# A change to a kernel

A Trainium2 kernel in raw Bass. Each change is traced through the code before it is run; then its result is given, and at the end why.

## The inputs

From the reference program:

~~~python
D_MODEL = 2048
BATCH = 1
SEQ = 256
DEPTH = 1
SB_HEADS = 8
SB_HEAD_DIM = 128
SB_WIDTH = SB_HEADS * SB_HEAD_DIM
MLA_HEADS = 8
MLA_NOPE_DIM = 128
MLA_ROPE_DIM = 64
MLA_V_DIM = 128
MLA_Q_RANK = 512
MLA_KV_RANK = 256
MLA_WIDTH = MLA_HEADS * MLA_V_DIM
MLA_QK_DIM = MLA_NOPE_DIM + MLA_ROPE_DIM
MIX_WIDTH = SB_WIDTH + MLA_WIDTH
ROPE_THETA = 10000.0
Q_BLOCK = 128
IN_PROJ_WIDTH = 3 * SB_WIDTH + MLA_Q_RANK + MLA_KV_RANK + MLA_ROPE_DIM
IN_SPLITS = [SB_WIDTH, 2 * SB_WIDTH, 3 * SB_WIDTH, 3 * SB_WIDTH + MLA_Q_RANK,
             3 * SB_WIDTH + MLA_Q_RANK + MLA_KV_RANK]
PEER_HEADS = 8
PEER_N_KEYS = 128
PEER_N_EXPERTS = PEER_N_KEYS * PEER_N_KEYS
PEER_QUERY_DIM = 256
PEER_HALF = PEER_QUERY_DIM // 2
PEER_TOPK = 16
PEER_CHUNK = 128
NORM_EPS = 1e-6
kernel_name = "hymba_sba_mla_peer_adaln_block"
_drawn_inputs = setup_inputs
def setup_inputs(seed: int = 0) -> dict:
    key = jax.random.key(seed)
    ks = jax.random.split(key, 24)
    f32 = jnp.float32
    D = D_MODEL
    def nrm(k, shape, scale):
        return jax.random.normal(k, shape, f32) * scale
    def gain(k, shape):
        return 1.0 + 0.02 * jax.random.normal(k, shape, f32)
    offset = jax.random.randint(ks[2], (BATCH, 1), 0, 1024, dtype=jnp.int32)
    positions = (offset + jnp.arange(SEQ, dtype=jnp.int32)[None, :]).astype(jnp.int32)
    return {
        "x": nrm(ks[0], (BATCH, SEQ, D), 1.0),
        "c": nrm(ks[1], (BATCH, D), 1.0),
        "positions": positions,
        "w_ada": nrm(ks[3], (DEPTH, D, 6 * D), D ** -0.5),
        "b_ada": nrm(ks[4], (DEPTH, 6 * D), 0.02),
        "norm1_g": gain(ks[5], (DEPTH, D)),
        "w_in": nrm(ks[6], (DEPTH, D, IN_PROJ_WIDTH), D ** -0.5),
        "mla_q_norm_g": gain(ks[7], (DEPTH, MLA_Q_RANK)),
        "w_uq": nrm(ks[8], (DEPTH, MLA_Q_RANK, MLA_HEADS * MLA_QK_DIM), MLA_Q_RANK ** -0.5),
        "mla_kv_norm_g": gain(ks[9], (DEPTH, MLA_KV_RANK)),
        "w_ukv": nrm(ks[10], (DEPTH, MLA_KV_RANK, MLA_HEADS * (MLA_NOPE_DIM + MLA_V_DIM)), MLA_KV_RANK ** -0.5),
        "out_norm_sba_g": gain(ks[11], (DEPTH, SB_WIDTH)),
        "out_norm_mla_g": gain(ks[12], (DEPTH, MLA_WIDTH)),
        "w_o": nrm(ks[13], (DEPTH, MIX_WIDTH, D), MIX_WIDTH ** -0.5),
        "norm2_g": gain(ks[14], (DEPTH, D)),
        "w_peer_q": nrm(ks[15], (DEPTH, D, PEER_HEADS * PEER_QUERY_DIM), D ** -0.5),
        "peer_keys1": nrm(ks[16], (DEPTH, PEER_HEADS, PEER_N_KEYS, PEER_HALF), PEER_HALF ** -0.5),
        "peer_keys2": nrm(ks[17], (DEPTH, PEER_HEADS, PEER_N_KEYS, PEER_HALF), PEER_HALF ** -0.5),
        "peer_u": nrm(ks[18], (DEPTH, PEER_N_EXPERTS, D), D ** -0.5),
        "peer_v": nrm(ks[19], (DEPTH, PEER_N_EXPERTS, D), PEER_HEADS ** -0.5),
        "final_norm_g": gain(ks[20], (D,)),
    }
def setup_inputs(seed=0):
    import zlib
    import numpy as np
    out = dict(_drawn_inputs(seed))
    spreads = {}
    factors = {'norm1_g': 3.943,
     'mla_q_norm_g': 8.0,
     'mla_kv_norm_g': 4.349,
     'out_norm_sba_g': 14.246,
     'out_norm_mla_g': 14.623,
     'norm2_g': 10.403,
     'final_norm_g': 8.47}
    for name, (base, spread) in spreads.items():
        noise = np.random.default_rng([zlib.crc32(name.encode()), seed]).standard_normal(out[name].shape)
        drawn = base * np.exp(spread * noise) if base else spread * noise
        out[name] = __import__('jax').numpy.asarray(drawn.astype(out[name].dtype))
    for name, factor in factors.items():
        out[name] = (out[name] * factor).astype(out[name].dtype)
    return out
~~~

## The kernel

This version passes the check below. Parts that the changes do not touch are left out, as marked.

~~~python
import math
from contextlib import ExitStack
import numpy as np
import concourse.bass as bass
from concourse import mybir
ALU = mybir.AluOpType
ACT = mybir.ActivationFunctionType
AX = mybir.AxisListType
F32 = mybir.dt.float32
F32R = mybir.dt.float32r
I32 = mybir.dt.int32
U32 = mybir.dt.uint32
P = 128
D = 2048
KC = D // P
T = 256
TT = T // P
H = 8
QR, KVR, ROPE, HALF = 512, 256, 64, 32
NK = 128
TOPK = 16
# ... lines 22 to 26 left out
SLOTS = TT * H * TOPK
QJOBS = TT * H
QUAD = 32
QUADS = P // QUAD
GROUPS = TOPK // QUADS
KB = 1024
HALF_SLOTS = SLOTS // TT
HALF_GROUPS = HALF_SLOTS // QUADS
ALL_GROUPS = SLOTS // QUADS
# ... lines 36 to 41 left out
def build(nc, x, c, positions, w_ada, b_ada, norm1_g, w_in, mla_q_norm_g, w_uq, mla_kv_norm_g,
# ... lines 43 to 125 left out
    iota16 = small("iota16", [P, TOPK])
# ... lines 127 to 136 left out
    expert = small("expert", [P, TT * H, TOPK], U32)
    gate = small("gate", [P, QJOBS, TOPK])
    gate_sum = small("gate_sum", [P, TT * H])
    hidden = small("hidden", [P, 4, TOPK])
    hidden_half = small("hidden_half", [P, 4, TOPK])
    kept = small("kept", [P, 2, TOPK])
    sparse = small("sparse", [P, TOPK], U32)
    halves = small("halves", [P, TT, 2, H, TOPK])
# ... lines 145 to 147 left out
    expert_rows = small("expert_rows", [P, QJOBS, GROUPS, QUADS], U32)
    weight_rows = small("weight_rows", [P, 2, GROUPS, QUADS])
    tk_v = small("tk_v", [P, 3, TOPK])
    tk_i = small("tk_i", [P, 3, TOPK], U32)
    tk_ab = small("tk_ab", [P, 2, TOPK], U32)
    tk_f = small("tk_f", [P, 2, TOPK])
    tk_at = small("tk_at", [P, 2, TOPK])
    diag = [small(f"diag{b}", [P, QUAD]) for b in range(TOPK)]
# ... lines 156 to 158 left out
    oh = ps[:, 5, :].rearrange("p (s r) -> p s r", r=TOPK)
# ... lines 160 to 191 left out
        def wait(self, eng, n=None):
# ... lines 193 to 195 left out
    ring_loaded = [[nc_sem(f"ring{s}_{half}_half_loaded") for half in ("first", "second")] for s in range(2)]
# ... lines 197 to 358 left out
    first_landed = [nc_sem(f"ada_first{b}_landed") for b in range(len(ada_first))]
    opened_loaded = [[nc_sem(f"opened{k}_{b}_loaded") for b in range(2)] for k in range(len(OPENING))]
    def first_load(eng, i):
        j, kc = divmod(i, KC)
        use, b = divmod(i, len(ada_first))
        if use:
            eng.wait_ge(first_steps, i - len(ada_first) + 1)
        eng.dma_start(ada_first[b][:, :, :], opening_view[:, kc, 0:2, 512 * j:512 * j + 512]).then_inc(first_landed[b], 16)
    def first_step(j, kc):
        i = KC * j + kc
        use, b = divmod(i, len(ada_first))
        nc.vector.wait_ge(first_landed[b], 16 * (use + 1))
        a, piece = first_acc[j % 2][:, :, :], ada_first[b][:, :, :]
        if kc == 0:
            if j >= 2:
                nc.vector.wait_ge(first_columns, j - 1)
            nc.vector.tensor_scalar(a, piece, cact[:, kc:kc + 1], None, ALU.mult).then_inc(first_steps, 1)
        else:
            nc.vector.wait_ge(first_steps, i)
            nc.vector.scalar_tensor_tensor(out=a, in0=piece, scalar=cact[:, kc:kc + 1], in1=a,
                                           op0=ALU.mult, op1=ALU.add).then_inc(first_steps, 1)
    def first_bank(j):
        return ps[:, 7 - j % 2, :]
    def summed_columns(j):
        nc.tensor.wait_ge(first_steps, KC * (j + 1))
        for s in range(2):
            for b in range(4):
                o = KC * s + 4 * j + b
                ins = nc.tensor.matmul(first_bank(j)[:, o:o + 1], first_acc[j % 2][:, s, P * b:P * b + P], ones[:, 0:1],
                                       start=(s == 0 and b == 0), stop=True, skip_group_check=True)
        ins.then_inc(first_columns, 1)
    def opened_read_through(eng, j, k):
        if j == 3:
            full(eng, f"{OPENING[k]}_1")
        else:
            eng.wait_ge(opened_read, len(OPENING) * j + k + 1)
    WIDTH = {name: width for name, _, width in IN_ITEMS}
    COL = {name: col for name, col, _ in IN_ITEMS}
    ADA_IN, ADA_OUT = 71, 86
    ada_after = {c: (37 + (c - 4) * 11 // 18, 37 + (c - 3) * 11 // 18) for c in range(4, 22)}
    ada_after.update({c: (48 + (c - 25) * 11 // 15, 48 + (c - 24) * 11 // 15) for c in range(25, 40)})
    JOBS = 2 * H
    neg_abs, log_term, decay_ready, log_weight, weight_exp, weights_ready = map(
        nc_sem, ("neg_abs", "log_term", "decay_ready", "log_weight", "weight_exp", "weights_ready"))
    row_max, row_exp, probs_ready, squares_ready, squares_summed, x2_loaded = map(
        nc_sem, ("row_max", "row_exp", "probs_ready", "squares_ready", "squares_summed", "x2_loaded"))
    SCALED, DECAY, WEIGHT = 0, 1, 2
    PROB, PROBT = 0, 1
    def diagonals(ap):
        return ap.rearrange("p (b n) -> p b n", n=P)[:, 0:3:2, :]
    def steps(k, *stages):
        return [(s, k - lag) for lag, s in stages if 0 <= k - lag < JOBS]
    grp_norm, x2_mixed, x2_part, x2_squared, x2_norm, xs2_act, xs2_vec = map(
        nc_sem, ("grp_norm", "x2_mixed", "x2_part", "x2_squared", "x2_norm", "xs2_act", "xs2_vec"))
    mix_high, mix_low = nc_sem("mix_high"), nc_sem("mix_low")
    a2_ready, keys_loaded = map(nc_sem, ("a2_ready", "keys_loaded"))
    def h2_evict(eng, u):
        bank = full(eng, f"h2T{u}")
        for k in range(2):
            ch = 2 * u + k
            if eng is nc.scalar:
                ins = nc.scalar.activation(h2T[:, ch, :], bank[:, T * k:T * k + T], ACT.Identity,
                                           bias=modc[:, SH2 + ch:SH2 + ch + 1], scale=a2c[:, ch:ch + 1])
            else:
                ins = nc.vector.tensor_scalar(h2T[:, ch, :], bank[:, T * k:T * k + T], a2c[:, ch:ch + 1],
                                              modc[:, SH2 + ch:SH2 + ch + 1], ALU.mult, ALU.add)
        empty(ins, f"h2T{u}")
    u_landed = [nc_sem(f"u_rows{b}_landed") for b in range(len(u_rows))]
    v_landed = [nc_sem(f"v_rows{b}_landed") for b in range(len(v_rows))]
    dense_landed = [nc_sem(f"dense_rows{b}_landed") for b in range(2)]
    first_dense_landed = nc_sem("first_dense_rows_landed")
    spare_landed = [nc_sem(f"spare_rows{b}_landed") for b in range(len(spare_rows))]
    tail_landed = nc_sem("tail_rows_landed")
    groups_used = nc_sem("v_row_groups_used")
    experts_ready, experts_spread, shifted, exponents, gates_ready, dots, activated, weighted, weights_spread, diagonal, summed, ident32_ready, halves_joined = map(
        nc_sem, ("experts_ready", "experts_spread", "shifted", "exponents", "gates_ready", "dots", "activated", "weighted",
                 "weights_spread", "diagonal", "summed", "ident32_ready", "halves_joined"))
    one_hots, row_hots, dense_used, dense_summed, dense_taken, dense_added = map(
        nc_sem, ("one_hots", "row_hots", "dense_used", "dense_summed", "dense_taken", "dense_added"))
    y_taken, y_added, y_squared, y_var, y_std, y_rstd, y_done, out_stored = map(
# ... lines 439 to 461 stand in the diff
            return TAIL_FREE + (n - TAIL) // 4
        ahead = AHEAD[(n >= SPARE[0][0]) + (n >= SPARE[0][1])]
        key = max(TAIL_FREE if n >= TAIL else 0, group_order(n // QUADS) + n % QUADS - ahead)
        return max(key, group_order(row_before[n] // QUADS) + 2) if row_before[n] is not None else key
    def diagonal_key(g):
        q, m = divmod(g, GROUPS)
        if q == QJOBS - 1:
            return QUADS * g + 8
        return max(26 if q == 0 else TOPK * (q + 1) + 5 + m, group_order(g - GROUPS) + 2 if g >= GROUPS else 0)
# ... lines 471 to 483 stand in the diff
    row_slots = [[] for _ in row_places]
    row_home, row_before = {}, {}
    for n in list(range(TAIL)) + list(range(TAIL + 4, LAST)):
        if TAIL + 4 <= n < TAIL + 6:
            b = len(v_rows) + n - TAIL - 4
        else:
            open_now = list(range(len(v_rows))) + [len(v_rows) + k for k, (first, end) in enumerate(SPARE) if first <= n < end]
            b = min(open_now, key=lambda b: row_slots[b][-1] if row_slots[b] else -1)
        row_home[n], row_before[n] = (b, len(row_slots[b])), row_slots[b][-1] if row_slots[b] else None
        row_slots[b].append(n)
    u_places = list(zip(u_rows + spare_rows[2:], u_landed + spare_landed[2:]))
    u_slots = [[] for _ in u_places]
    u_home, u_before = [], []
    for n in range(SLOTS):
        open_now = list(range(len(u_rows))) + [len(u_rows) + k for k, (first, end) in enumerate(U_SPARE) if first <= n < end]
        b = min(open_now, key=lambda b: u_slots[b][-1] if u_slots[b] else -1)
        u_home.append((b, len(u_slots[b])))
        u_before.append(u_slots[b][-1] if u_slots[b] else None)
        u_slots[b].append(n)
    def last_before_tail(b):
        return [n for n in row_slots[b] if n < TAIL][-1]
    def v_slot(n):
        if n >= LAST:
            b = n - LAST
            return u_rows[b], u_landed[b], 16 * (len(u_slots[b]) + 1)
        if TAIL <= n < TAIL + 4:
            return tail_rows[n - TAIL], tail_landed, 64
        b, use = row_home[n]
        return (*row_places[b], 16 * (use + 1))
    def group_used(eng, g):
        eng.wait_ge(groups_used, g + 1)
    def tile_of(i):
        return (i + 16) % 28 if i < 28 else i
    def weight_tile(tile):
        k = (tile >= WEIGHT_TILES[1]) + (tile >= WEIGHT_TILES[2])
        return dense_weight[k][:, tile - WEIGHT_TILES[k], :]
    def dense_place(s):
        if s < 3:
            return dense_rows[2 + s], first_dense_landed, 2
        b, use = (s - 3) % 2, (s - 3) // 2
        return dense_rows[b], dense_landed[b], use
    def dense_rows_used(eng, s):
        if s < DENSE:
            full(eng, f"S{s}")
        else:
            eng.wait_ge(dense_used, s - DENSE + 1)
    def dense_arrived(s):
        rows, landed, use = dense_place(s)
        nc.tensor.wait_ge(landed, 16 * (use + 1))
        return rows
    with nc.Block() as block:
        @block.sync
        def _(sp):
            for k, vecs in enumerate((VA, VB)):
                for v, r, n in vecs:
                    sp.dma_start(vrow[r:r + n, k, :], v[0].rearrange("(r q) -> r q", q=P)).then_inc(vec_loaded, 16)
            for i in range(4):
                first_load(sp, i)
            sp.dma_start(xs[:, :, :], x_view).then_inc(x_loaded, 16)
            for i in range(4, KC):
                first_load(sp, i)
            def open_item(k, name, j):
                w = opened[j % 2][k][:, :].rearrange("p (kc n) -> p kc n", kc=4)
                if j == 1 and k == 0:
                    full(sp, "xT7")
                if j >= 2:
                    opened_read_through(sp, j - 2, k)
                sp.dma_start(w[:, :, 0:WIDTH[name]], win_view[:, 4 * j:4 * j + 4, COL[name]:COL[name] + WIDTH[name]])\
                    .then_inc(opened_loaded[k][j % 2], 16)
            for j in range(4):
                for k, name in enumerate(OPENING):
                    open_item(k, name, j)
                    if j < 3:
                        for i in range(3 * k, 3 * k + 3):
                            first_load(sp, KC * (j + 1) + i)
                if j < 3:
                    for i in range(9, KC):
                        first_load(sp, KC * (j + 1) + i)
            for name, col, width in IN_ITEMS[3:]:
                if name == IN_ITEMS[4][0]:
# ... lines 564 to 586 left out
            for s in range(2 * DENSE):
# ... lines 588 to 592 left out
                if DENSE <= s < DENSE + 2:
                    group_used(sp, last_before_tail(len(v_rows) + (s - 3) % 2) // QUADS)
# ... lines 595 to 602 left out
        def _(pool):
# ... lines 604 to 625 left out
            st_.add(nc.gpsimd.iota(iota16[:, :], [[1, TOPK]], base=0, channel_multiplier=0,
# ... lines 627 to 649 left out
            def gather_u(n):
                b, use = u_home[n]
                buf, landed = u_places[b]
                if n % TOPK == 0:
                    pool.wait_ge(experts_ready, n // TOPK + 1)
# ... lines 655 to 662 left out
                gather(expert[:, n // TOPK, n % TOPK:n % TOPK + 1], buf, landed, peer_u[0])
            def gather_v(n):
# ... lines 665 to 668 left out
                q, m, c = n // TOPK, n // QUADS % GROUPS, n % QUADS
# ... lines 670 to 676 left out
                elif row_before[n] is not None:
                    group_used(pool, row_before[n] // QUADS)
# ... lines 679 to 690 left out
        def _(pe):
# ... lines 692 to 733 left out
            for n, (name, _, width) in enumerate(IN_ITEMS[3:]):
                banks = [take(pe, f"{name}_{i}") for i in range(2)]
                for m in range(PAIRS):
# ... lines 737 to 740 left out
                    for part, mine in ((w.high, (hT_high, hT_low)), (w.low, (hT_high,))):
                        for k in range(2):
                            ch = 2 * m + k
                            for h in mine:
                                first, last = ch == 0 and part is w.high and h is hT_high, ch == KC - 1 and part is w.low
                                if name[0] == "v":
                                    for t in range(TT):
                                        ins = nc.tensor.matmul(banks[t][:, 0:width], h[:, ch, P * t:P * t + P], w.of(part, k),
                                                               start=first, stop=last)
                                        if last:
                                            fill(ins, f"{name}_{t}")
                                else:
                                    for b in range(4):
                                        ins = nc.tensor.matmul(banks[b // 2][:, T * (b % 2):T * (b % 2) + T],
                                                               w.of(part, k, P * b, P), h[:, ch, :],
                                                               start=first and b % 2 == 0, stop=last, skip_group_check=True)
# ... lines 757 to 975 left out
            def row_group(g):
# ... lines 977 to 979 left out
                for n in range(QUADS * g, QUADS * g + QUADS):
                    _, landed, count = v_slot(n)
                    pe.wait_ge(landed, count)
                pe.wait_ge(diagonal, QUADS * (g + 1))
                first, last = g % HALF_GROUPS == 0, g % HALF_GROUPS == HALF_GROUPS - 1
                for k in range(4):
                    if g == HALF_GROUPS:
                        pe.wait_ge(y_taken, k + 1)
                    for c in range(QUADS):
                        rows, n = slice(QUAD * c, QUAD * c + QUAD), QUADS * g + c
                        ins = nc.tensor.matmul(ps[rows, k, :], diag[n % len(diag)][:, :], v_slot(n)[0][:, 512 * k:512 * k + 512],
                                               start=first, stop=last)
# ... lines 992 to 1040 left out
            for n in range(SLOTS + 40):
# ... lines 1042 to 1045 left out
                if n == G2_KEY:
                    pe.wait_ge(experts_ready, QJOBS)
# ... lines 1048 to 1059 left out
        def _(act):
# ... lines 1061 to 1168 left out
            def first(j):
# ... lines 1170 to 1200 left out
            for k in range(JOBS + 6):
                for stage, j in steps(k, (5, head_out), (3, second), (0, scaled_scores), (1, first)):
# ... lines 1203 to 1232 left out
                        gate_rows_out()
                    if n and m in (0, 1):
                        if n == 1 and m == 0:
                            act.wait_ge(grp_norm, 3)
                        first_group(n - 1, m)
                    if n and m in (6, 7):
                        square(2 * n - 2 + m - 6)
                    if n == 3 and m in (5, 6):
                        first_group(3, m - 5)
            for u in range(4):
                b = full(act, f"kT{u}")
                empty(nc.scalar.copy(kT[:, 4 * u:4 * u + 4, :].rearrange("p h n -> p (h n)"), b), f"kT{u}")
            square(6)
            square(7)
            act.wait_ge(x2_norm, 1)
            nc.scalar.activation(st[:, 2:4], st[:, 2:4], ACT.Sqrt).then_inc(x2_norm, 1)
            act.wait_ge(x2_norm, 3)
            for c in range(2):
                cols = slice(1024 * c, 1024 * c + 1024)
                nc.scalar.activation(xs2[:, 0, cols], x2[:, 0, cols], ACT.Copy, scale=st[:, 2:3]).then_inc(xs2_act, 1)
            act.wait_ge(a2_ready, 1)
            for u in range(0, 8, 2):
                h2_evict(nc.scalar, u)
            def query(u):
                b = full(act, f"p{u}")
                if u >= 2:
                    full(act, f"sc{u - 2}")
                empty(nc.scalar.copy(pq[:, u % 2, :, :].rearrange("p s t -> p (s t)"), b), f"p{u}")
            def scores_out(u):
                b = full(act, f"sc{u}")
                empty(nc.scalar.copy(s_all[:, :, 2 * u:2 * u + 2, :], b.rearrange("p (s t n) -> p t s n", s=2, t=TT)), f"sc{u}")
            def token_rows_out(u):
                t, c = u // 4, u % 4
                empty(nc.scalar.copy(h2[:, t, 512 * c:512 * c + 512], full(act, f"h2_{u}")), f"h2_{u}")
            def exponent(q):
                act.wait_ge(shifted, q + 1)
                g = gate[:, q, :]
                nc.scalar.activation(g, g, ACT.Exp, accum_out=gate_sum[:, q:q + 1]).then_inc(exponents, 1)
            def gelu(q):
                if q < HALVED:
                    act.wait_ge(dots, TOPK * (q + 1))
                else:
                    act.wait_ge(halves_joined, q + 1 - HALVED)
                d = hidden[:, q % 4, :]
                nc.scalar.activation(d, d, ACT.Gelu).then_inc(activated, 1)
            def last_gelu(m):
                act.wait_ge(halves_joined, QJOBS - HALVED + m)
                d = hidden[:, (QJOBS - 1) % 4, QUADS * m:QUADS * m + QUADS]
                nc.scalar.activation(d, d, ACT.Gelu).then_inc(activated, 1)
            def square(t, c):
                act.wait_ge(y_added, 4 * t + c + 1)
                if c:
                    act.wait_ge(y_squared, 4 * t + c)
                nc.scalar.activation(scaled[t][:, 512 * c:512 * c + 512], x2[:, t, 512 * c:512 * c + 512], ACT.Square,
                                     accum_out=st[:, 8 + 4 * t + c:9 + 4 * t + c]).then_inc(y_squared, 1)
            def std(t):
                act.wait_ge(y_var, t + 1)
                nc.scalar.activation(st[:, 2 + t:3 + t], st[:, 2 + t:3 + t], ACT.Sqrt).then_inc(y_std, 1)
            def spread(dst, src):
                for c in range(QUADS):
                    for i in range(QUADS):
                        ins = nc.scalar.copy(dst[QUAD * i:QUAD * i + QUAD, :, c], src[QUAD * c:QUAD * c + QUAD, i:TOPK:QUADS])
                return ins
            def spread_experts(q):
                act.wait_ge(experts_ready, q + 1)
                spread(expert_rows[:, q, :, :], expert[:, q, :]).then_inc(experts_spread, 1)
            for u in range(H):
                if u == 4:
                    for k in range(4, 8):
                        token_rows_out(k)
                query(u)
                if u == 0:
                    token_rows_out(0)
                scores_out(u)
                if u == 0:
                    for k in range(1, 4):
                        token_rows_out(k)
                if u == 4:
                    exponent(0)
                    exponent(1)
# ... lines 1313 to 1323 stand in the diff
            def last_spread(m):
                q = QJOBS - 1
                act.wait_ge(weighted, q + 1 + m)
                for c in range(QUADS):
                    for i in range(QUADS):
                        ins = nc.scalar.copy(weight_rows[QUAD * i:QUAD * i + QUAD, q % 2, m, c:c + 1],
                                             kept[QUAD * c:QUAD * c + QUAD, q % 2, QUADS * m + i:QUADS * m + i + 1])
                ins.then_inc(weights_spread, 1)
            def diagonals_of(g):
                q, m = divmod(g, GROUPS)
                if g == 0:
                    act.wait_ge(ident32_ready, 1)
                if m == 0 or q == QJOBS - 1:
                    act.wait_ge(weights_spread, q + 1 + (m if q == QJOBS - 1 else 0))
                if g >= GROUPS:
                    group_used(act, g - GROUPS)
                for c in range(QUADS):
                    nc.scalar.activation(diag[(QUADS * g + c) % len(diag)][:, :], ident32[:, :], ACT.Copy,
                                         scale=weight_rows[:, q % 2, m, c:c + 1]).then_inc(diagonal, 1)
            def tile_out(i):
                empty(nc.scalar.activation(weight_tile(tile_of(i)), full(act, f"S{i}")[:, 0:T], ACT.Gelu), f"S{i}")
            def row_hot(i):
                t, b = divmod(i, BATCHES)
                if i >= 2:
                    full(act, f"dw{(i - 2) // BATCHES}_{(i - 2) % BATCHES}")
                hot = low_hot[i % 2]
                if b == 0:
                    copied(act, f"slots{t}")
                for k in range(BATCH):
                    ins = nc.scalar.activation(hot[:, k, :], iota128[:, :], ACT.Abs, scale=-1.0,
                                               bias=slot_rows[:, 1, BATCH * b + k:BATCH * b + k + 1])
                act_steps.add(ins)
                act_steps.wait(act)
                nc.scalar.activation(hot[:, :, :], hot[:, :, :].bitcast(F32), ACT.Relu, scale=-1.0, bias=1.0).then_inc(row_hots, 1)
            def slots_out(t):
                bank = full(act, f"slots{t}")
                if t:
                    act.wait_ge(one_hots, BATCHES)
                    act.wait_ge(row_hots, BATCHES)
                else:
                    act.wait_ge(experts_ready, QJOBS)
                ins = nc.scalar.copy(slot_rows[:, :, :].rearrange("p k t -> p (k t)"), bank[:, 0:3 * P])
# ... lines 1366 to 1372 stand in the diff
                if n % TOPK == 0 and TOPK < n < SLOTS:
                    gelu(n // TOPK - 1)
                if n == 26 or n % TOPK == 4 and 2 * TOPK < n < SLOTS:
                    spread_weights(n // TOPK - 1)
                for m in range(GROUPS):
                    if n == TAIL + QUADS * (m + 1):
                        last_gelu(m)
                    if n == TAIL + QUADS * (m + 1) + 3:
                        last_spread(m)
                for g in due(diagonal_key, ALL_GROUPS, n):
                    diagonals_of(g)
                for i in due(tile_key, DENSE, n - 1):
                    tile_out(i)
                if n == G2_KEY + 1:
                    act.wait_ge(dots, u_slots[len(u_rows)][-1] + 1)
                    for g in range(4):
                        empty(nc.scalar.copy(g2b[:, 512 * g:512 * g + 512], full(act, f"g2b{g}")), f"g2b{g}")
                if n == piece_key(DENSE - 1) + 7:
                    for g in range(4):
                        empty(nc.scalar.copy(fgb[g // 2][:, 512 * (g % 2):512 * (g % 2) + 512], full(act, f"fg{g}")), f"fg{g}")
                for t in range(TT):
                    if n == batch_key(BATCHES * t) - 1:
                        slots_out(t)
                for i in due(batch_key, TT * BATCHES, n):
                    row_hot(i)
            nc.scalar.preload_act_table_set("sqrt_and_others")
            for t in range(TT):
                if t == 0:
                    act.wait_ge(dense_added, TT * 4)
                for c in range(4):
                    square(t, c)
                std(t)
        @block.vector
        def _(dve):
            v = vec_steps
            def step(ins):
                v.add(ins)
                v.wait(dve)
            full(dve, "vecA")
            empty(nc.vector.tensor_copy(vcA[:, :], ps[:, unit["vecA"][0], 0:P]), "vecA")
            full(dve, "vecB")
            empty(nc.vector.tensor_copy(vcB[:, :], ps[:, unit["vecB"][0], 0:54]), "vecB")
            dve.wait_ge(silu_exp, 1)
            step(nc.vector.tensor_scalar_add(cact[:, :], cact[:, :], 1.0))
            step(nc.vector.reciprocal(cact[:, :], cact[:, :]))
            nc.vector.tensor_tensor(cact[:, :], cact[:, :], vcB[:, 0:KC], ALU.mult).then_inc(cact_ready, 1)
            dve.wait_ge(cact_ready, 1)
            for kc in range(7):
                first_step(0, kc)
            dve.wait_ge(row_var, 1)
            nc.vector.tensor_scalar(st[:, 2:4], st[:, 0:2], 1.0 / D, EPS, ALU.mult, ALU.add).then_inc(row_var, 1)
            dve.wait_ge(row_std, 1)
            nc.vector.reciprocal(st[:, 2:4], st[:, 2:4]).then_inc(row_rstd, 1)
            for kc in range(7, 10):
                first_step(0, kc)
            dve.wait_ge(const_ready, 2)
            dve.wait_ge(pos_loaded, 16)
            step(nc.vector.tensor_copy(st[:, 8:10], posi[:, :]))
            for t in range(TT):
                v.add(nc.vector.tensor_scalar(trig[:, 1, HALF * t:HALF * t + HALF], trig[:, 0, 0:HALF],
                                              st[:, 8 + t:9 + t], None, ALU.mult))
            v.wait(dve)
            MAGIC = 1.5 * 2 ** 23
            C1, C2 = 6.28125, 0.0019350051879882812
            C3 = float(2 * math.pi - C1 - C2)
            for r, turn, shift in ((2, 0.0, 0.0), (3, 0.25, math.pi / 2)):
                step(nc.vector.tensor_scalar(trig[:, 4, :], trig[:, 1, :], 1 / (2 * math.pi), turn, ALU.mult, ALU.add))
                step(nc.vector.tensor_scalar(trig[:, 4, :], trig[:, 4, :], MAGIC, None, ALU.add))
                step(nc.vector.tensor_scalar(trig[:, 4, :], trig[:, 4, :], MAGIC, None, ALU.subtract))
                src = trig[:, 1, :]
                for part in (C1, C2, C3):
                    step(nc.vector.scalar_tensor_tensor(out=trig[:, r, :], in0=trig[:, 4, :], scalar=-part,
                                                        in1=src, op0=ALU.mult, op1=ALU.add))
                    src = trig[:, r, :]
                step(nc.vector.tensor_scalar(trig[:, r, :], trig[:, r, :], shift, 3.1415925, ALU.add, ALU.min))
                ins = nc.vector.tensor_scalar(trig[:, r, :], trig[:, r, :], -3.1415925, None, ALU.max)
                if r == 2:
                    step(ins)
            ins.then_inc(trig_arg, 1)
            for kc in range(10, KC):
# ... lines 1453 to 1692 left out
            def top16(part, values, places, src, again):
                first, second = ((values[:, k:k + 8], places[:, k:k + 8]) for k in (0, 8))
                if part == 0:
                    nc.vector.max(first[0], src)
                elif part == 1:
                    nc.vector.max_index(first[1], first[0], src)
                    nc.vector.match_replace(again, first[0], src, -3e38)
# ... lines 1700 to 1704 left out
            def candidates():
                nc.vector.tensor_tensor(cand[:, 0, :].rearrange("p (a b) -> p a b", b=TOPK),
                                        tk_v[:, 0, :].unsqueeze(2).broadcast_to([P, TOPK, TOPK]),
                                        tk_v[:, 1, :].unsqueeze(1).broadcast_to([P, TOPK, TOPK]), ALU.add)
# ... lines 1709 to 1717 left out
            def match():
                nc.vector.tensor_tensor(oh[:, :, :], iota16[:, :].unsqueeze(1).broadcast_to([P, 2 * TOPK, TOPK]),
                                        tk_f[:, :, :].rearrange("p s k -> p (s k)").unsqueeze(2).broadcast_to([P, 2 * TOPK, TOPK]),
                                        ALU.is_equal)
                fence()
            def pick():
                m = oh[:, :, :].rearrange("p (s k) r -> p s k r", s=2)
                nc.vector.tensor_tensor(m, m, tk_at[:, :, :].unsqueeze(2).broadcast_to([P, 2, TOPK, TOPK]), ALU.mult)
# ... lines 1726 to 1746 left out
            def dot(n):
                b, use = u_home[n]
                rows, landed = u_places[b]
                q, k = divmod(n, TOPK)
# ... lines 1751 to 1764 left out
                some = QUADS if q == QJOBS - 1 else TOPK
# ... lines 1766 to 1783 left out
            def last_weights(m):
                q, some = QJOBS - 1, slice(QUADS * m, QUADS * m + QUADS)
# ... lines 1786 to 1861 left out
            def serve(n):
                q, k = divmod(n, TOPK)
# ... lines 1864 to 1867 left out
                for job in range(1, QJOBS):
                    first, slots = retrieval_slots(job)
                    if 0 <= n - first < slots:
                        for part in range(RETRIEVAL * (n - first) // slots, RETRIEVAL * (n - first + 1) // slots):
                            retrieve(part, job)
                    if n == max(first + slots + 1, 31 + job):
# ... lines 1874 to 1876 left out
                if n == 24 or 1 < q < QJOBS and k == 2:
                    weights(q - 1)
                for m in range(GROUPS):
                    if n == TAIL + QUADS * (m + 1) + 1:
# ... lines 1881 to 1935 left out
~~~

## The check

Each version is built for the chip and then run in the instruction-level simulator with its race detector on. The run must end, and the outputs must be finite and agree with the reference within bounds. A version can fail by a data race, a semaphore race, a deadlock, NaN or inf, wrong values, a read of memory that it has not written, or a refusal by the build. The simulator fills memory that was never written with NaN and refuses most reads of bytes that still belong to an earlier tile.

## Change 1, to the kernel above

~~~diff
--- before.py
+++ after.py
@@ -439,23 +439,24 @@
         nc_sem, ("y_taken", "y_added", "y_squared", "y_var", "y_std", "y_rstd", "y_done", "out_stored"))
     LAST = SLOTS - len(u_rows)
     HALVED = 6
-    LEAD, LAG = 31, 20
+    LEAD, LAG = 39, 20
     HOT_KEY, HOT_END = 107, 168
-    LEAD_GROUPS, LAG_GROUPS = (HOT_KEY - LEAD) // QUADS, (HOT_END - LAG) // QUADS
+    LEAD_GROUPS, LAG_GROUPS = 13, (HOT_END - LAG) // QUADS
     TAIL = SLOTS - TOPK
     TAIL_FREE = 254
-    SPARE = [(76, 124), (76, 124)]
+    SPARE = [(52, 116), (52, 116)]
     U_SPARE = [(104, 140), (104, SLOTS)]
     G2_KEY = 146
     AHEAD = 5, 6, 4
     def group_order(g):
-        between = HOT_KEY + (g - LEAD_GROUPS) * (HOT_END - HOT_KEY) // (LAG_GROUPS - LEAD_GROUPS)
-        return max(QUADS * g + LAG, min(QUADS * g + LEAD, between))
+        if g < LEAD_GROUPS:
+            return LEAD + g * (HOT_KEY - LEAD) // LEAD_GROUPS
+        return max(QUADS * g + LAG, HOT_KEY + (g - LEAD_GROUPS) * (HOT_END - HOT_KEY) // (LAG_GROUPS - LEAD_GROUPS))
     def gather_key(n):
         if n < 2:
-            return 24
+            return 27
         if n < len(v_rows):
-            return 31
+            return 33
         if n >= LAST:
             return SLOTS
         if TAIL <= n < TAIL + 6:
@@ -471,13 +472,14 @@
     def group_key(g):
         return max(group_order(g), diagonal_key(g))
     def tile_key(i):
-        return 22 + 2 * i
+        return 31 + 37 * i // 20
     def batch_key(i):
         return HOT_KEY + 9 * i // 5 + (3 if i >= BATCHES else 0)
     def piece_key(j):
         return 166 + 21 * j // 10
     def retrieval_slots(q):
-        return (5 * q - 5, 5) if q < H else (5 * H - 5 + 4 * (q - H), 4)
+        first = (0, 0, 12, *(27 + 16 * k // 3 for k in range(QJOBS - 2)))
+        return first[q], first[q + 1] - first[q]
     def due(key, count, n):
         return (i for i in range(count) if key(i) == n)
     row_places = list(zip(v_rows + spare_rows[:2], v_landed + spare_landed[:2]))
@@ -1313,11 +1315,6 @@
                 if u == 5:
                     spread_experts(0)
                     gelu(0)
-                if u == 6:
-                    for q in range(2, 5):
-                        exponent(q)
-                if u == 7:
-                    exponent(5)
             def spread_weights(q):
                 act.wait_ge(weighted, q + 1)
                 spread(weight_rows[:, q % 2, :, :], kept[:, q % 2, :]).then_inc(weights_spread, 1)
@@ -1366,7 +1363,7 @@
                 empty(ins, f"slots{t}")
             for n in range(1, SLOTS + 40):
                 for q in range(1, QJOBS):
-                    if n == sum(retrieval_slots(q)) and q >= 6:
+                    if n == sum(retrieval_slots(q)) and q > 1:
                         exponent(q)
                     if n == max(sum(retrieval_slots(q)), 31 + q):
                         spread_experts(q)
~~~

### Trace

1. The diff, hunk by hunk.
 - `LEAD` goes 31 to 39 and `LEAD_GROUPS` 19 to 13. `SPARE` goes (76, 124) to (52, 116). `group_order` gets a sloped first part. This moves `v_rows`/`spare_rows` homes, PE group keys, diagonal keys and the `groups_used` waits.
 - `gather_key`: 24 to 27 for n < 2, 31 to 33 for n < `len(v_rows)`.
 - `tile_key`: 22 + 2i to 31 + 37i//20 (the `S` units, `dense_weight`).
 - `retrieval_slots`: table-driven, touching when vector fills `tk_*`, `oh` (PSUM bank 5), `expert`, `gate`.
 - Scalar: exponents 2..5 leave the `u` loop, and the `n` loop takes every q > 1.

2. The retrieval table. `first` holds 3 + 14 = 17 entries, so `first[q + 1]` at q = 15 reads index 16, which is legal. Values: 0, 0, 12, 27, 32, 37, 43, 48, 53, 59, 64, 69, 75, 80, 85, 91, 96. Job 1 has slots 0..11, job 2 has 12..26, job 3 has 27..31, job 15 has 91..95. Widths are 12, 15, then 5 or 6, so `RETRIEVAL * (n - first) // slots` never divides by zero and every part runs once, jobs in order without overlap.

3. Is each exponent issued once and in order? `exponent(0)` and `exponent(1)` stay at u == 4; the removed calls were 2..5; the loop now issues q = 2 at 27, q = 3 at 32, up to q = 15 at 96. `gate` normalisation on vector is keyed `max(first + slots + 1, 31 + job)`: job 2 at 33, job 15 at 97, each after the scalar key. `range(1, SLOTS + 40)` contains all of them. The `exponents` count climbs 1..16 without a gap.

4. Could `exponent(1)` at u == 4 now block? `act.wait_ge(shifted, 2)` needs vector to be deep in job 1, up to slot 9 instead of slot 4, so dots 0..9 may precede it if the dot is served first. `gelu(0)` at u == 5 already waits `dots >= 16`, so dots 0..15 needed nothing later than `scores_out(5)`. The only new hazard is a dot among 5..9 that needs `query(5)` or `scores_out(5)`. The first-use waits of `gather_u` are left out; `token_rows_out(0..7)` are all issued by then. No printed line makes the cycle, so it remains an open risk.

5. Does pool get the expert indices in time? `gather_u(16)` waits `experts_ready` 2, finished by vector slot 11. `gather_u(32)` waits 3, finished by slot 26. Job 3 (n = 48) is ready by 31, job 15 (n = 240) by 95. Each finishes before vector's own dot of that job, so there is no self-wait. `spread_experts(q)` runs at `max(first[q + 1], 31 + q)`: 32, 33, 34, 37, 43, ..., 96. `gather_v` of job 1 (g = 4) has `group_order` 39 + 272//13 = 59, less 5; job 6 (g = 24) has 107 + 11·61//24 = 134. The spreads come first.

6. Group order. g = 0: 39; g = 1: 44; g = 12: 39 + 816//13 = 101; g = 13: `max(72, 107)` = 107; g = 36: `max(164, 165)` = 165; g = 37: 168 on both arms; afterwards 4g + 20 as before. It is monotone. `diagonal_key` of g = 4 is `max(37, 41)` = 41, of g = 16 `max(85, 103)` = 103, so `diagonal` counts also rise in order of g.

7. Does stretching the early groups let `weight_rows` be overwritten? It has two slots, `q % 2`. `spread_weights(q)` runs at 16(q + 1) + 4, before `diagonals_of` in the same n, and destroys job q − 2. For job j the last diagonal must come before 16j + 52.
 - j = 0: 26 against 52.
 - j = 1: go(3) + 2 = 56 against 68.
 - j = 2: go(7) + 2 = 77 against 84.
 - j = 3: go(11) + 2 = 96 + 2 = 98 against 100.
 - j = 4: go(15) + 2 = 112 + 2 = 114 against 116.
 - j = 5: go(19) + 2 = 124 against 132.
 - j = 8: go(31) + 2 = 154 against 180.
 All hold, two keys at the tightest. Reads and overwrite both sit on the scalar queue, which the Trainium skill's TensorE page gives as strict FIFO; the later write follows the reads through several `group_used` waits.

8. The `diag` ring. `diagonals_of(g)` reuses the tiles of g − 4 and waits `group_used(act, g - GROUPS)`. PE reaches row group g − 4 at `group_key(g - 4)`. For g − 4 = 12 that is `max(101, diagonal_key(12))`, where `diagonal_key(12)` = max(69, go(8) + 2 = 82), so 101, and scalar waits at 103. For g − 4 = 40 it is 181 against a scalar key of `max(197, 182)` = 197. No wait points forward.

9. The spare rows. At n = 52, `group_order(13)` − 6 = 101 is the earliest gather into `spare_rows[:2]`; formerly n = 76, `group_order(19)` − 6 = 101. The times match. At the end, go(29) = 107 + 16·61//24 = 147, equal to the old go(31) = 147. The `sp` wait now names a group no later than 28 (go = 145), and `last_before_tail` is computed from `row_slots`, so it follows the change. `AHEAD` indexes on `SPARE[0]`, also following. Reuse of a row waits `group_used(pool, row_before[n] // QUADS)`, keyed `group_order + 2`, above the matching `group_key` even at g = 40 (181 against 182).

10. First gathers. n < 2 at 27 and n < `len(v_rows)` at 33 precede `group_key(0)` = 39. Pool may stop at those rows, but job 0's spread is issued at u == 5, before scalar's n loop. `spread_weights(0)` at 26 still precedes the diagonals of job 0. Closed.

11. Tiles. The step is 1 or 2, so no key is skipped: i = 0 at 31, i = 20 at 68, i = 28 at 82, i = 39 at 103. Scalar drains at key + 1. With about 40 tiles the last drain, 104, precedes `slots_out(0)` at 106. The value of `DENSE` is left out; 42 tiles would put a drain at 107.

12. Does later retrieval overlap a reuse of its memory? It formerly ended at slot 66, now at 95. `oh` is bank 5; `row_group` writes banks 0..3; `slots_out(0)` and the PE line at `G2_KEY` wait `experts_ready, QJOBS`, so those two follow retrieval by semaphore. Tiles from 28 up begin draining at 83, formerly 79. If `dense_weight` shared bytes with `s_all` or `cand`, 83..95 could collide; those allocations are left out, and `tile_out` itself shows only the `S` wait. This cannot be settled from the printed lines.

13. Weighing. No printed count, index or wait fails. The riskiest traced access is the `weight_rows` overwrite at key 100, closed by `diagonal_key(15)` = 98. Open risks are a memory overlap under longer retrieval (a race) and the earlier need of dots 5..9 at u == 4 (a deadlock). The matching keys of 101 and 147 indicate consistent rescheduling. The forecast is a pass.

Verdict before the run: it passes the check (chance of passing: 67 in 100).

### Result

The version failed with a data race.

~~~text
RaceCondition: Single-core race (core 0)
WRITE(weight_rows_189) without proper synchronization with prior op READ(weight_rows_189) which is Activation instruction #760, but this WRITE is only synchronized with Activation instructions through #758.
Prior Instruction I-8243 : ACT Activation wait:S[v_row_groups_used]>=12 out=[dt.float32@diag12_207_set:[[32, 128], [1, 32]]] in=[dt.float32@ident32_187_set:[[32, 128], [1, 32]], 0, dt.float32@weight_rows_189_set+28:[[32, 128], [1, 1]], 0] func=ActivationFunctionType.Copy  update:S[diagonal]++1
Current Instruction I-8250 : ACT TensorCopy wait:S[weighted]>=6 out=[dt.float32@weight_rows_189_set+16:[[32, 32], [4, 4]]] in=[dt.float32@kept_182_set+16:[[32, 32], [4, 4]]] 
~~~

## Trying a fix

Current I-8250, waiting `weighted` >= 6, is `spread_weights(5)` at n = 100. Prior I-8243, waiting `v_row_groups_used` >= 12 and reading `weight_rows` + 28 into diag12, is `diagonals_of(15)`, c = 0. Job 3's slot is overwritten. The change's `group_order(11)` = 39 + 748//13 = 96 moves that read to 98 (formerly 77). `weights(5)` at 98 likely waits for `gelu(5)`, issued at 96, so `weighted` covers only Activation instructions before the read: #758, not #760. Step 7's FIFO argument does not order completion. Job j's last diagonal must precede key 16j + 48. Job 4 repeats the slip at 114 against 112; the other jobs hold. The writer needs job q - 2's diagonal count, TOPK * (q - 1). A wait in `spread_weights` supplies it for every job and keeps the new schedule.

~~~diff
--- before.py
+++ after.py
@@ -1317,4 +1317,6 @@
                     gelu(0)
             def spread_weights(q):
+                if q >= 2:
+                    act.wait_ge(diagonal, TOPK * (q - 1))
                 act.wait_ge(weighted, q + 1)
                 spread(weight_rows[:, q % 2, :, :], kept[:, q % 2, :]).then_inc(weights_spread, 1)
~~~

At q = 5 the wait is for 64, reached by group 15 at key 98; at q = 6 it is for 80, reached at 114 before 116. All counted increments are issued earlier on the same queue, so it adds no forward wait, and later ones follow the counted ones. `last_spread` stays covered: job 13 ends at 232, before `last_gelu(0)` at 244. The remaining risk is a second fault in left-out memory reuse under the longer retrieval. Chance of passing: 82 in 100.

The patched version passed the check.

The run confirms that the added wait orders the reads before the overwrite; the patched version was not run on a chip. It cures the fault and keeps the whole schedule.

- "must precede key 16j + 48" is too strong: another wait may cover a later read, as `row_hot(4)` likely does for job 4, with `BATCHES` left out.
- "for every job" is false: `last_spread` overwrites job 13's slot without it.

Moving `diagonal_key(15)` before 96 could also serve job 3, but it was not tried, and `diagonals_of(15)` waits for row group 11, whose key is itself 96, so that group would have to move too.

## Why change 1 failed

The deciding rule is the message's: same-queue issue order does not order this write after the read. A semaphore wait or an explicit drain has to cover the read's completion.

The kernel before the change ran g = 15 at 77, before `gelu(5)`, and reached `group_used(act, 15)` at 93. Both come before the overwrite at 100.

Chip harm is not settled: the Trainium skill calls ScalarE's queue strict FIFO and measures stale same-engine read-after-write, while the fault here is a write after a read, and no version was run on a chip.

The trace in hindsight. Step 7 reached the place and closed it wrongly: "Both sit on the scalar queue", ordered because "the later write follows the reads through several `group_used` waits". Queue order was taken for completion, and the waits were not counted. The last such wait before key 100 is `group_used(act, 11)`; `group_used(act, 15)` needs g = 19, at key 114. By the sum that compares with the `gelu` key, jobs 0 to 2 give 26, 56, 77 against 48, 64, 80.

Job 4 is late too, but a second race does not follow: for any `BATCHES` above 4 (its value is left out), `row_hot(4)` is issued at key 114 after those diagonals, and its `act_steps.wait(act)` waits for a later instruction of the same engine before the overwrite at 116.

Step 13 repeats the closing of key 100 by 98. The risks left open in steps 4 and 12 did not show in the patched version, which keeps the schedule.

To carry over. When a schedule change moves reads of a double-buffered tile later, find the last semaphore wait that proves those reads complete before the overwrite, and compare its count with theirs; being earlier on the same ScalarE queue does not satisfy this checker.
